# A change to a kernel

A Trainium2 kernel in Tile for eight cores. Each change is traced through the code before it is run; then its result is given, and at the end why.

## The inputs

From the reference program:

~~~python
D_MODEL = 1024
BATCH = 1
SEQ = 256
DEPTH = 2
N_MIXERS = 2
N_SSM_LAYERS = (DEPTH + 1) // 2
N_ATTN_LAYERS = DEPTH // 2
SSM_WIDTH = D_MODEL
SSM_GROUP = 16
SSM_GROUPS = SSM_WIDTH // SSM_GROUP
SSM_STATE = 64
DT_MIN = 1e-3
DT_MAX = 1e-1
HEAD_DIM = 128
N_HEADS = D_MODEL // HEAD_DIM
ATTN_WIDTH = N_HEADS * HEAD_DIM
ROT_DIM = HEAD_DIM // 4
ROPE_THETA = 500000.0
MOBA_BLOCK = 256
MOBA_TOPK = 3
Q_CHUNK = 128
NORM_EPS = 1e-6
kernel_name = "hybrid_s5_moba_interleaved"
~~~

The reference program's inputs, by name, type and shape, before any split over the cores:

~~~text
x: bfloat16 [1, 256, 1024]
norm_g: bfloat16 [2, 1024]
ssm_w_in: bfloat16 [1, 1024, 2048]
ssm_a_re: bfloat16 [1, 64, 64]
ssm_a_im: bfloat16 [1, 64, 64]
ssm_log_dt: bfloat16 [1, 64]
ssm_b_re: bfloat16 [1, 64, 64, 16]
ssm_b_im: bfloat16 [1, 64, 64, 16]
ssm_c_re: bfloat16 [1, 64, 16, 64]
ssm_c_im: bfloat16 [1, 64, 16, 64]
ssm_d: bfloat16 [1, 1024]
ssm_w_glu: bfloat16 [1, 1024, 1024]
ssm_b_glu: bfloat16 [1, 1024]
ssm_w_out: bfloat16 [1, 1024, 1024]
attn_w_in: bfloat16 [1, 1024, 4096]
attn_q_gain: bfloat16 [1, 128]
attn_k_gain: bfloat16 [1, 128]
attn_w_out: bfloat16 [1, 1024, 1024]
~~~

## The kernel

This version passes the check below.

~~~python
import math
from concourse import mybir
import concourse.bass as bass
A = mybir.AluOpType
AF = mybir.ActivationFunctionType
F32 = mybir.dt.float32
BF = mybir.dt.bfloat16
HF = mybir.dt.float16
I32 = mybir.dt.int32
X = mybir.AxisListType.X
EPS = 1e-6
MAGIC = 12582912.0
TWO_PI = 6.2831845
T = 4
NCH = 256 // T
HC = NCH // 2
NP = T + 1
def input_shard_spec():
    S = ("core_a", "core_b", "hbm")
    return {
        "x": (None, None, S),
        "norm_g": (None, S),
        "ssm_a_re": (None, S, None),
        "ssm_a_im": (None, S, None),
        "ssm_log_dt": (None, S),
        "ssm_b_re": (None, S, None, None),
        "ssm_b_im": (None, S, None, None),
        "ssm_c_re": (None, S, None, None),
        "ssm_c_im": (None, S, None, None),
        "ssm_d": (None, S),
        "ssm_w_glu": (None, None, S),
        "ssm_b_glu": (None, S),
        "ssm_w_out": (None, None, S),
        "attn_w_out": (None, None, S),
    }
def bc(ap, axis, shape):
    return ap.unsqueeze(axis).broadcast_to(shape)
def kernel(tc, ins, outs):
    nc = tc.nc
    V, S, G, PE, SY = nc.vector, nc.scalar, nc.gpsimd, nc.tensor, nc.sync
    out = outs[0]
    D = mybir.DependencyInfo(mybir.DependencyClass.Sync, mybir.DependencyReason.DATA)
    with tc.sbuf_pool(name="sb", bufs=1) as sb, tc.psum_pool(name="ps", bufs=1) as pp:
        def st(name, shape, dt=F32):
            return sb.tile(shape, dt, name=name)
        def pt(name, shape, tag, dt=F32):
            return pp.tile(shape, dt, name=name, tag="b%d" % tag)
        def ex(name, dt=HF):
            return [st(name + str(b), [128, 8, 128], dt) for b in range(2)]
        x_all, y_all, y2_all, h_all, o_all, f_all = ex("x_all"), ex("y_all"), ex("y2_all"), ex("h_all"), ex("o_all"), ex("f_all", BF)
        ssx_all = st("ssx_all", [128, 8, 2])
        ssh_all = [st("ssh_all%d" % b, [128, 8, 1]) for b in range(2)]
        shared = [t[:] for t in x_all + y_all + y2_all + h_all + o_all + f_all + ssh_all] + [ssx_all[:]]
        with tc.manual_schedule(), tc.collective(replica_groups=[list(range(8))], sems=15, shared_outs=shared) as cc:
            seq = [0]
            def gather(dst, src, repeat="R p f -> S p R f", sizes=None):
                n = seq[0]
                seq[0] += 1
                cc.remote_dma_broadcast_einops(dst, src, remote_sem=cc.sems[n], repeat=repeat, sizes=sizes)
                trig = cc.last_trigger
                cc.wait_inc(cc.sems[n], 16, acquire=[dst])
                return trig
            def gather_rows(dst, src):
                return gather(dst, src, "R (q k) f -> S (R q) k f", {"k": 8})
            def after(ins_, trg):
                tc.add_manual_dep(ins_.ins, trg.ins.name, D, reason="after send")
            def groups4(name):
                return ins[name][0].rearrange("(i g) p -> (g p) i", g=2)
            ldt, mk = st("ldt", [1, 8], BF), st("mk", [1, 2, 128], BF)
            x_nat = st("x_nat", [128, 2, 128], BF)
            ng = st("ng", [128, 2], BF)
            lib, lrb = st("lib", [128, 4], BF), st("lrb", [128, 4], BF)
            Bn = [st("Bn%d" % r, [128, 4, 16], BF) for r in range(2)]
            def load_b(eng, r):
                eng.dma_start(out=Bn[r][:], in_=ins["ssm_b_im" if r else "ssm_b_re"][0].rearrange("(i g) p c -> (g p) i c", g=2))
            S.preload_act_table_set("exp_and_others")
            SY.dma_start(out=lrb[:], in_=groups4("ssm_a_re"))
            S.dma_start(out=x_nat[:], in_=ins["x"][0].rearrange("(b p) n -> p b n", p=128))
            S.dma_start(out=lib[:], in_=groups4("ssm_a_im"))
            S.dma_start(out=ldt[:], in_=ins["ssm_log_dt"][:, :])
            S.dma_start(out=ng[:], in_=ins["norm_g"].rearrange("l p -> p l"))
            pid = SY.partition_id()
            w_u, w_z = ([st("w_%s%d" % (n, j), [128, 4, 128], BF) for j in range(2)] for n in "uz")
            wsrc = ins["ssm_w_in"][0].rearrange("(p k) (h n) -> p h k n", p=128, h=2)
            def load_win(t, h, j):
                return SY.dma_start(out=t[j][:], in_=wsrc[:, h, 4 * j:4 * j + 4, bass.ds(pid * 128, 128)])
            Cn = [st("Cn%d" % r, [128, 64], BF) for r in range(2)]
            for j in range(2):
                load_win(w_u, 0, j)
            load_b(SY, 1)
            load_b(SY, 0)
            db, bg = st("db", [128, 1], BF), st("bg", [128, 1], BF)
            SY.dma_start(out=db[:], in_=ins["ssm_d"].rearrange("l p -> p l"))
            SY.dma_start(out=bg[:], in_=ins["ssm_b_glu"].rearrange("l p -> p l"))
            wrm = st("wrm", [128, 512], BF)
            V.memset(wrm[:], 0.0)
            ident, idh = st("ident", [128, 128], BF), st("idh", [128, 128], HF)
            V.memset(ident[:], 1.0)
            rfi, pos, pcol = st("rfi", [128, 16]), st("pos", [128, 2]), st("pcol", [128, 2], I32)
            cst, rf = st("cst", [128, 16]), st("rf", [128, 16])
            V.memset(cst[:, 9:10], -math.log(2 * math.pi))
            V.memset(mk[:], 0.0)
            for g in range(2):
                V.memset(mk[:, g, 64 * g:64 * g + 64], 1.0)
            kmp, kmr = st("kmp", [128, NP]), st("kmr", [128, NCH])
            G.affine_select(out=ident[:], in_=ident[:], compare_op=A.is_equal, fill=0.0, base=0,
                            pattern=[[-1, 128]], channel_multiplier=1)
            G.iota(rfi[:], pattern=[[1, 16]], base=0, channel_multiplier=0, allow_small_or_imprecise_dtypes=True)
            G.iota(pos[:], pattern=[[128, 2]], base=0, channel_multiplier=1, allow_small_or_imprecise_dtypes=True)
            G.iota(kmp[:], pattern=[[1, NP]], base=0, channel_multiplier=0, allow_small_or_imprecise_dtypes=True)
            G.iota(kmr[:], pattern=[[T, NCH]], base=0, channel_multiplier=0, allow_small_or_imprecise_dtypes=True)
            G.iota(pcol[:, 0:1], pattern=[[0, 1]], base=0, channel_multiplier=1)
            for r, n in ((0, "ssm_c_re"), (1, "ssm_c_im")):
                G.dma_start(out=Cn[r][:], in_=ins[n][0].rearrange("g c p -> (g c) p"))
            S.activation(rf[:], rfi[:], AF.Exp, scale=-math.log(500000.0) / 16.0, bias=cst[:, 9:10])
            ra, rt = st("ra", [128, 2, 2, 16]), st("rt", [128, 2, 16])
            for b in range(2):
                G.tensor_scalar(ra[:, 1, b], rf[:], pos[:, b:b + 1], None, op0=A.mult)
            G.tensor_scalar(rt[:], ra[:, 1], MAGIC, MAGIC, op0=A.add, op1=A.subtract)
            G.tensor_tensor(ra[:, 1], ra[:, 1], rt[:], op=A.subtract)
            V.memset(cst[:, 0:4], math.e)
            V.memset(cst[:, 4:8], -0.5)
            V.memset(cst[:, 8:9], math.pi / 2)
            V.memset(cst[:, 10:11], EPS / 2)
            V.tensor_copy(idh[:], ident[:])
            W = [st("W%d" % r, [128, T, 4, 2, 16], BF) for r in range(2)]
            tb = [st("tb%d" % b, [128, 2, 128], HF) for b in range(2)]
            cmask = st("cmask", [128, 128], BF)
            Vt = st("Vt", [128, NP, 2, 4, 2, 16], BF)
            Kl = st("Kl", [128, T, 32], BF)
            MT = st("MT", [128, 2, 4, NCH])
            Sb = st("Sb", [128, 2, 4, NCH + 2], BF)
            mag = st("mag", [128, NP, 4])
            for r in range(2):
                V.memset(W[r][:], 0.0)
            V.memset(mag[:, 0], 1.0)
            def warm(t, n):
                for _ in range(n):
                    PE.matmul(t[:], wrm[:, 0:128], wrm[:], start=True, stop=True)
            def bank(name, tag, n):
                t = pt(name, [128, 512], tag)
                warm(t, n)
                return t[:, 0:128]
            V.memset(Sb[:, :, :, 0:2], 0.0)
            V.memset(Vt[:], 0.0)
            dt_, lrdt, phi, t0, t1, den, rden, ivr, ivi = (st("sm%d" % j, [128, 4])[:] for j in range(9))
            u_ps = [pt("u_ps%d" % b, [128, 512], 4 + b) for b in range(2)]
            warm(u_ps[0], 5)
            xt_ps = pt("xt_ps", [128, 2, 128], 0, BF)
            dt_ps = pt("dt_ps", [128, 4], 1)
            xg = [st("xg%d" % b, [128, 128], HF) for b in range(2)]
            ssx = st("ssx", [128, 2])
            scr, scr2 = st("scr", [128, 128], BF), st("scr2", [128, 128], BF)
            for b in range(2):
                PE.transpose(xt_ps[:, b], x_nat[:, b], ident[:])
            for g in range(2):
                PE.matmul(dt_ps[:], mk[:, g], ldt[:].rearrange("o (i g) -> o g i", g=2)[:, g], start=(g == 0), stop=(g == 1))
            S.activation(dt_, dt_ps[:], AF.Exp)
            S.preload_act_table_set("trig_and_small")
            for b in range(2):
                V.scalar_tensor_tensor(scr2[:], x_nat[:, b], 1.0, x_nat[:, b], op0=A.mult, op1=A.mult, accum_out=ssx[:, b:b + 1])
            trig = gather(ssx_all[:], ssx[:])
            rs0, rs0b, pmask = st("rs0", [128, 4]), st("rs0b", [128, 2]), st("pmask", [128, 2])
            V.tensor_scalar(phi, lib[:], 1.0 / (2 * math.pi), None, op0=A.mult)
            V.tensor_tensor(den, lrb[:], lrb[:], op=A.mult)
            V.tensor_tensor(lrdt, lrb[:], dt_, op=A.mult)
            V.tensor_tensor(phi, phi, dt_, op=A.mult)
            V.tensor_tensor(t1, lib[:], lib[:], op=A.mult)
            V.tensor_scalar(t0, phi, MAGIC, MAGIC, op0=A.add, op1=A.subtract)
            V.tensor_tensor(den, den, t1, op=A.add)
            V.tensor_tensor(phi, phi, t0, op=A.subtract)
            V.reciprocal(rden, den)
            G.tensor_tensor(mag[:, 1], cst[:, 0:4], lrdt, op=A.pow)
            angp, angpt = st("angp", [128, 2, NP, 4]), st("angpt", [128, NP, 4])
            angr, angrt = st("angr", [128, 2, 4, NCH]), st("angrt", [128, 4, NCH])
            abp = st("abp", [128, 2, NP, 4])
            rotb = st("rotb", [128, 2, 4, NCH], BF)
            rcs = st("rcs", [128, 2, 2, 16])
            V.tensor_tensor(angp[:, 1], bc(phi, 1, [128, NP, 4]), bc(kmp[:], 2, [128, NP, 4]), op=A.mult)
            V.tensor_tensor(ivr, lrb[:], rden, op=A.mult)
            V.tensor_scalar(angpt[:], angp[:, 1], MAGIC, MAGIC, op0=A.add, op1=A.subtract)
            V.tensor_tensor(ivi, lib[:], rden, op=A.mult)
            V.tensor_tensor(angp[:, 1], angp[:, 1], angpt[:], op=A.subtract)
            V.tensor_scalar(xg[0][:], xt_ps[:, 0], ng[:, 0:1], None, op0=A.mult)
            V.tensor_tensor(mag[:, 2], mag[:, 1], mag[:, 1], op=A.mult)
            V.tensor_scalar(xg[1][:], xt_ps[:, 1], ng[:, 0:1], None, op0=A.mult)
            V.tensor_tensor(mag[:, 3:5], mag[:, 1:3], bc(mag[:, 2], 1, [128, 2, 4]), op=A.mult)
            V.tensor_reduce(rs0[:, 0:2], ssx_all[:].rearrange("p r b -> p b r"), axis=X, op=A.add)
            V.tensor_scalar(rs0b[:], rs0[:, 0:2], 1.0 / 1024, EPS, op0=A.mult, op1=A.add)
            gather_rows(x_all[0][:], xg[0][:])
            gather_rows(x_all[1][:], xg[1][:])
            ngf = st("ngf", [128, 1])
            G.tensor_copy(ngf[:], ng[:, 1:2])
            for j in range(2):
                after(load_win(w_z, 1, j), trig)
            w_glu, w_out, w_ao = (st(n, [128, 8, 128], BF) for n in ("w_glu", "w_out", "w_ao"))
            w_at = [st("w_at%d" % q, [128, 8, 2, 128], BF) for q in range(2)]
            asrc = ins["attn_w_in"][0].rearrange("(p k) (q n) -> p q k n", p=128, q=4)
            def load_wat(q, k0=0, k1=8):
                return SY.dma_start(out=w_at[q // 2][:, k0:k1, q % 2], in_=asrc[:, q, k0:k1, bass.ds(pid * 128, 128)])
            SY.dma_start(out=w_glu[:], in_=ins["ssm_w_glu"][0].rearrange("(p k) n -> p k n", p=128))
            gb = st("gb", [128, 2, 128], BF)
            SY.dma_start(out=gb[:, 0], in_=ins["attn_q_gain"][:, :].broadcast_to([128, 128]))
            SY.dma_start(out=gb[:, 1], in_=ins["attn_k_gain"][:, :].broadcast_to([128, 128]))
            SY.dma_start(out=w_out[:], in_=ins["ssm_w_out"][0].rearrange("(p k) n -> p k n", p=128))
            load_wat(0)
            load_wat(1)
            load_wat(2)
            def sincos(dst, ang):
                S.activation(ang[:, 0], ang[:, 1], AF.Abs)
                S.activation(dst[:, 1], ang[:, 1], AF.Sin, scale=TWO_PI)
                S.activation(dst[:, 0], ang[:, 0], AF.Sin, scale=-TWO_PI, bias=cst[:, 8:9])
            sincos(abp, angp)
            mgr, mgi = st("mgr", [128, NP, 4]), st("mgi", [128, NP, 4])
            f1, f2, sF = (st(n, [128, 2, NP, 4]) for n in ("f1", "f2", "sF"))
            Fk = [st("Fk%d" % r, [128, T, 4], BF) for r in range(2)]
            shF = [128, 2, NP, 4]
            G.tensor_tensor(rs0[:, 2:4], rs0b[:], cst[:, 4:6], op=A.pow)
            G.tensor_tensor(angr[:, 1], bc(phi, 2, [128, 4, NCH]), bc(kmr[:], 1, [128, 4, NCH]), op=A.mult)
            V.tensor_tensor(mgr[:], mag[:], bc(ivr, 1, [128, NP, 4]), op=A.mult)
            V.tensor_tensor(mgi[:], mag[:], bc(ivi, 1, [128, NP, 4]), op=A.mult)
            V.tensor_scalar(pcol[:, 1:2], pcol[:, 0:1], 4, 1, op0=A.logical_shift_right, op1=A.bitwise_and)
            V.tensor_tensor(f1[:], abp[:], bc(mgr[:], 1, shF), op=A.mult)
            V.tensor_tensor(f2[:], abp[:], bc(mgi[:], 1, shF), op=A.mult)
            V.tensor_copy(pmask[:, 1:2], pcol[:, 1:2])
            V.tensor_tensor(sF[:, 0], f1[:, 0], f2[:, 1], op=A.add)
            V.tensor_tensor(sF[:, 1], f1[:, 1], f2[:, 0], op=A.subtract)
            V.tensor_scalar(pmask[:, 0:1], pmask[:, 1:2], -1.0, 1.0, op0=A.mult, op1=A.add)
            for r in range(2):
                V.tensor_tensor(Fk[r][:], sF[:, r, 1:], sF[:, r, 0:T], op=A.subtract)
            shW = [128, T, 4, 16]
            wt = [st("wt%d" % j, shW, BF) for j in range(4)]
            Bb = [bc(Bn[r][:], 1, shW) for r in range(2)]
            Fb = [bc(Fk[r][:], 3, shW) for r in range(2)]
            def wcomb(r, op):
                for g in range(2):
                    P0 = slice(64 * g, 64 * g + 64)
                    V.tensor_tensor(W[r][P0, :, :, g], wt[2 * r][P0], wt[2 * r + 1][P0], op=op)
            G.tensor_tensor(wt[2][:], Bb[1], Fb[0], op=A.mult)
            G.tensor_tensor(wt[3][:], Bb[0], Fb[1], op=A.mult)
            V.tensor_tensor(wt[0][:], Bb[0], Fb[0], op=A.mult)
            V.tensor_tensor(wt[1][:], Bb[1], Fb[1], op=A.mult)
            V.tensor_scalar(angrt[:], angr[:, 1], MAGIC, MAGIC, op0=A.add, op1=A.subtract)
            wcomb(0, A.subtract)
            V.tensor_tensor(abp[:], abp[:], bc(mag[:], 1, [128, 2, NP, 4]), op=A.mult)
            wcomb(1, A.add)
            G.tensor_tensor(angr[:, 1], angr[:, 1], angrt[:], op=A.subtract)
            u_n = [st("u_n%d" % b, [128, 128], HF) for b in range(2)]
            uT = st("uT", [128, NCH, T], HF)
            W_ps = [pt("W_ps%d" % r, [128, T, 128], 2 + r, BF) for r in range(2)]
            Wt = [st("Wt%d" % r, [128, T, 128], BF) for r in range(2)]
            uT_ps = [pt("uT_ps%d" % b, [128, 128], 1 if b else 7, HF) for b in range(2)]
            def proj(b):
                for k in range(8):
                    PE.matmul(u_ps[b][:, 0:128], x_all[b][:, k], w_u[k // 4][:, k % 4], start=(k == 0), stop=(k == 7))
            def unorm(b):
                S.activation(u_n[b][:], u_ps[b][:, 0:128], AF.Copy, scale=rs0[:, 2 + b:3 + b])
            def utrans(b):
                PE.transpose(uT_ps[b][:], u_n[b][:], idh[:])
            def ucopy(b):
                S.copy(uT[:, HC * b:HC * b + HC].rearrange("p j t -> p (j t)"), uT_ps[b][:])
            def wtrans(r):
                for k in range(T):
                    PE.transpose(W_ps[r][:, k], W[r][:, k].rearrange("p i g c -> p (i g c)"), ident[:])
            Cm = [st("Cm%d" % r, [128, 2, 64], BF) for r in range(2)]
            C_ps = pt("C_ps", [128, 2, 4, 2, 16], 6, BF)
            Cc = [st("Cc%d" % r, [128, 4, 16], BF) for r in range(3)]
            xg2 = st("xg2", [128, 2, 128])
            def cmask2(r):
                for g in range(2):
                    S.activation(Cm[r][:, g], Cn[r][:], AF.Copy, scale=pmask[:, g:g + 1])
            cmask2(0)
            warm(u_ps[0], 9)
            proj(0)
            unorm(0)
            cmask2(1)
            proj(1)
            unorm(1)
            for r in range(2):
                PE.transpose(C_ps[:, r].rearrange("p i g c -> p (i g c)"), Cm[r][:].rearrange("p g q -> p (g q)"), ident[:])
            utrans(0)
            wtrans(0)
            utrans(1)
            wtrans(1)
            warm(u_ps[0], 2)
            for r in range(2):
                for g in range(2):
                    P0 = slice(64 * g, 64 * g + 64)
                    S.copy(Cc[r][P0], C_ps[P0, r, :, g])
            for g in range(2):
                P0 = slice(64 * g, 64 * g + 64)
                S.activation(Cc[2][P0], C_ps[P0, 0, :, g], AF.Copy, scale=-1.0)
            ucopy(0)
            ucopy(1)
            sincos(rotb, angr)
            V.tensor_copy(Wt[0][:], W_ps[0][:])
            V.tensor_copy(Wt[1][:], W_ps[1][:])
            shV = [128, NP, 4, 16]
            vt = [st("vt%d" % j, shV, BF) for j in range(4)]
            Ab = [bc(abp[:, r], 3, shV) for r in range(2)]
            Cb = [bc(Cc[r][:], 1, shV) for r in range(3)]
            V.tensor_tensor(vt[0][:], Cb[0], Ab[0], op=A.mult)
            V.tensor_tensor(vt[1][:], Cb[1], Ab[1], op=A.mult)
            dbf, dd, hb, zh = st("dbf", [128, 1]), st("dd", [128, 128], BF), st("hb", [128, 1]), st("zh", [128, 2])
            G.tensor_tensor(vt[2][:], Cb[1], Ab[0], op=A.mult)
            G.tensor_tensor(vt[3][:], Cb[2], Ab[1], op=A.mult)
            G.tensor_copy(dbf[:], db[:])
            for r in (1, 0):
                for g in range(2):
                    P0 = slice(64 * g, 64 * g + 64)
                    G.tensor_tensor(Vt[P0, :, r, :, g], vt[3 if r else 0][P0], vt[2 if r else 1][P0], op=A.subtract)
            G.tensor_scalar(zh[:], rs0[:, 2:4], 0.5, None, op0=A.mult)
            G.tensor_scalar(hb[:], bg[:], 0.5, None, op0=A.mult)
            Xp = [pt("Xp%d" % i, [128, 2, NCH], (6, 4, 5, 2)[i]) for i in range(4)]
            for r in range(2):
                for t in range(T):
                    for i in range(4):
                        R = slice(32 * i, 32 * i + 32)
                        PE.matmul(Xp[i][:, r], Wt[r][R, T - 1 - t], uT[R, :, t], start=(t == 0), stop=(t == T - 1),
                                  tile_position=(32 * i, 0))
            Pt = [st("Pt%d" % r, [128, 4, NCH], BF) for r in range(2)]
            r1, r2 = st("r1", [128, 2, 4, NCH], BF), st("r2", [128, 2, 4, NCH], BF)
            Xs = [st("Xs%d" % i, [128, 2, NCH], BF) for i in range(3)]
            for i in range(3):
                S.copy(Xs[i][:], Xp[i][:])
            for i in (3, 0, 1, 2):
                src = Xp[i] if i == 3 else Xs[i]
                V.tensor_tensor(r1[:, :, i], src[:], bc(rotb[:, 0, i], 1, [128, 2, NCH]), op=A.mult)
                V.tensor_tensor(r2[:, :, i], src[:], bc(rotb[:, 1, i], 1, [128, 2, NCH]), op=A.mult)
            S.activation(xg2[:], xt_ps[:], AF.Copy, scale=ngf[:])
            S.copy(MT[:], mag[:, T].unsqueeze(1).unsqueeze(3).broadcast_to([128, 2, 4, NCH]))
            V.tensor_tensor(Pt[0][:], r1[:, 0], r2[:, 1], op=A.add)
            V.tensor_tensor(Pt[1][:], r1[:, 1], r2[:, 0], op=A.subtract)
            V.memset(MT[:, :, :, 0:1], 0.0)
            Rs = [st("Rs%d" % r, [128, 4, NCH], BF) for r in range(2)]
            for r in range(2):
                V.tensor_tensor_scan(Rs[r][:].rearrange("p i j -> p (i j)"), MT[:, r].rearrange("p i j -> p (i j)"),
                                     Pt[r][:].rearrange("p i j -> p (i j)"), initial=0.0, op0=A.mult, op1=A.add)
            q1, q2 = st("q1", [128, 2, 4, NCH], BF), st("q2", [128, 2, 4, NCH], BF)
            for r in range(2):
                V.tensor_tensor(q1[:, r], Rs[r][:], rotb[:, 0], op=A.mult)
                V.tensor_tensor(q2[:, r], Rs[r][:], rotb[:, 1], op=A.mult)
            V.tensor_tensor(Sb[:, 0, :, 2:], q1[:, 0], q2[:, 1], op=A.subtract)
            V.tensor_tensor(Sb[:, 1, :, 2:], q1[:, 1], q2[:, 0], op=A.add)
            z_ps = [pt("z_ps%d" % b, [128, 128], 7 if b else 1) for b in range(2)]
            zt, sz = ([st(n + str(b), [128, 128], d) for b in range(2)] for n, d in (("zt", F32), ("sz", HF)))
            for b in range(2):
                for k in range(8):
                    PE.matmul(z_ps[b][:], x_all[b][:, k], w_z[k // 4][:, k % 4], start=(k == 0), stop=(k == 7))
            sincos(rcs, ra)
            S.preload_act_table_set("gelu_apprx_tanh_and_others")
            S.activation(dd[:], ident[:], AF.Copy, scale=dbf[:])
            for b in range(2):
                G.memset(tb[b][:], 0.0)
            G.memset(cmask[:], 0.0)
            G.affine_select(out=cmask[:], in_=cmask[:], compare_op=A.is_ge, fill=-1e30, base=0,
                            pattern=[[-1, 128]], channel_multiplier=1)
            ctab, stab = st("ctab", [128, 2, 2, 128]), st("stab", [128, 2, 2, 2, 16])
            for b in range(2):
                for h in range(2):
                    shp = [128, 2, 16]
                    G.tensor_tensor(ctab[:, b, :, 16 * h:16 * h + 16], gb[:, :, 16 * h:16 * h + 16], bc(rcs[:, 0, b], 1, shp), op=A.mult)
                    G.tensor_tensor(stab[:, b, :, h], gb[:, :, 16 - 16 * h:32 - 16 * h], bc(rcs[:, 1, b], 1, shp), op=A.mult)
            G.tensor_scalar(stab[:, :, :, 0], stab[:, :, :, 0], -1.0, None, op0=A.mult)
            for b in range(2):
                G.tensor_copy(ctab[:, b, :, 32:], gb[:, :, 32:])
            y_ps = [bank("y_ps%d" % b, 3 + b, (1 - b) * 5).rearrange("p (j t) -> p j t", t=T) for b in range(2)]
            K_ps = pt("K_ps", [128, T, 32], 6)
            for i in range(4):
                R = slice(32 * i, 32 * i + 32)
                for r in range(2):
                    PE.matmul(K_ps[R], W[r][:, 0, i].rearrange("p g c -> p (g c)"),
                              Vt[:, 0:T, r, i].rearrange("p k g c -> p k (g c)"),
                              start=(r == 0), stop=(r == 1), tile_position=(0, 32 * i))
            S.copy(Kl[:], K_ps[:])
            for b in range(2):
                S.activation(zt[b][:], z_ps[b][:], AF.Tanh, scale=zh[:, b:b + 1])
            yT = [st("yT%d" % b, [128, 128], HF) for b in range(2)]
            for b in range(2):
                J = slice(HC * b, HC * b + HC)
                PE.matmul(y_ps[b][:], dd[:], uT[:, J], start=True, stop=False)
                for k in range(T):
                    for i in range(4):
                        R = slice(32 * i, 32 * i + 32)
                        PE.matmul(y_ps[b][R, :, k:T], Kl[R, k], uT[R, J, 0:T - k], start=False, stop=False,
                                  tile_position=(32 * i, 32 * i))
            for b in range(2):
                for t in range(T):
                    for r in range(2):
                        for i in range(4):
                            R = slice(32 * i, 32 * i + 32)
                            PE.matmul(y_ps[b][R, :, t], Vt[:, t + 1, r, i].rearrange("p g c -> p (g c)"),
                                      Sb[:, r, i, 1 + HC * b:1 + HC * b + HC],
                                      start=False, stop=(r == 1 and t == T - 1), tile_position=(0, 32 * i))
            for b in range(2):
                act = S.activation(yT[b][:], y_ps[b][:].rearrange("p j t -> p (j t)"), AF.Gelu_apprx_tanh)
                gather_rows(y_all[b][:], yT[b][:])
            after(load_wat(3, 0, 4), act)
            sT_ps = pt("sT_ps", [128, 2, 128], 2, HF)
            szT = st("szT", [128, 2, 128], HF)
            wz = [st("wz%d" % b, [128, 128]) for b in range(2)]
            for b in range(2):
                V.tensor_scalar(zt[b][:], zt[b][:], 1.0, rs0[:, 2 + b:3 + b], op0=A.add, op1=A.mult)
                V.tensor_tensor(sz[b][:], z_ps[b][:], zt[b][:], op=A.mult)
                PE.transpose(sT_ps[:, b], sz[b][:], idh[:])
            S.activation(szT[:], sT_ps[:], AF.Copy, scale=0.25)
            for b in range(2):
                V.tensor_tensor(wz[b][:], yT[b][:], szT[:, b], op=A.mult)
            g_ps = [bank("g_ps%d" % b, 5 * b, (1 - b) * 5) for b in range(2)]
            th, y2 = ([st(n + str(b), [128, 128], d) for b in range(2)] for n, d in (("th", F32), ("y2", HF)))
            for b in range(2):
                for k in range(8):
                    PE.matmul(g_ps[b][:], w_glu[:, k], y_all[b][:, k], start=(k == 0), stop=(k == 7))
                act = S.activation(th[b][:], g_ps[b][:], AF.Tanh, scale=0.5, bias=hb[:])
                V.scalar_tensor_tensor(y2[b][:], th[b][:], 1.0, wz[b][:], op0=A.add, op1=A.mult)
                gather_rows(y2_all[b][:], y2[b][:])
            after(load_wat(3, 4, 8), act)
            S.preload_act_table_set("exp_and_others")
            h_ps = [bank("h_ps%d" % b, 6 - 4 * b, (1 - b) * 5) for b in range(2)]
            hn_ps = [pt("hn_ps%d" % b, [128, 128], 3 + b) for b in range(2)]
            hg = [st("hg%d" % b, [128, 128], HF) for b in range(2)]
            h_nat = [st("h_nat%d" % b, [128, 128]) for b in range(2)]
            ssh = [st("ssh%d" % b, [128, 1]) for b in range(2)]
            def hT(b):
                for k in range(8):
                    PE.matmul(h_ps[b][:], w_out[:, k], y2_all[b][:, k], start=(k == 0), stop=(k == 7))
                V.scalar_tensor_tensor(hg[b][:], h_ps[b][:], ng[:, 1:2], xg2[:, b], op0=A.mult, op1=A.add)
                gather_rows(h_all[b][:], hg[b][:])
            def hN(b):
                for k in range(8):
                    PE.matmul(hn_ps[b][:], y2_all[b][:, k], w_out[:, k], start=(k == 0), stop=(k == 7))
            def hS(b):
                V.tensor_tensor(h_nat[b][:], hn_ps[b][:], x_nat[:, b], op=A.add)
                S.activation(scr[:], h_nat[b][:], AF.Square, accum_out=ssh[b][:])
                gather(ssh_all[b][:], ssh[b][:])
            hT(0)
            hN(0)
            hS(0)
            hT(1)
            hN(1)
            hS(1)
            def two(name, shape, dt=F32):
                return [st(name + str(b), shape, dt) for b in range(2)]
            k_ps = [pt("k_ps%d" % b, [128, 128], (1, 0)[b]) for b in range(2)]
            q_ps = [pt("q_ps%d" % b, [128, 128], (7, 5)[b]) for b in range(2)]
            vz_ps = [[None, None], [None, None]]
            mx, nm, lsum, rl, rv = (two(n, [128, 1]) for n in ("mx", "nm", "lsum", "rl", "rv"))
            pin, pw = st("pin", [128, 6]), st("pw", [128, 6])
            def col(t, j):
                return t[:, j:j + 1]
            rq, rk, hf = ([col(pw, j) for j in js] for js in ((2, 4), (0, 3), (1, 5)))
            m4 = [col(pin, 1), col(pin, 5)]
            ss = st("ss", [128, 6])
            ms = two("ms", [128, 8])
            sqs = [two("sqs%d" % b, [128, 128], BF) for b in range(2)]
            raw, dg = two("raw", [128, 2, 128], HF), two("dg", [128, 128], HF)
            qkT = two("qkT", [128, 2, 128], HF)
            vn, zt2, zu2, sz2 = two("vn", [128, 128], HF), two("zt2", [128, 128]), two("zu2", [128, 128]), two("sz2", [128, 128], HF)
            p = two("p", [128, 256], HF)
            szT2 = two("szT2", [128, 128], HF)
            pT = two("pT", [128, 2, 128], HF)
            oz = two("oz", [128, 128], HF)
            fin = two("fin", [128, 128], BF)
            s_ps = [None, None]
            def mmk(b):
                for k in range(8):
                    PE.matmul(k_ps[b][:], h_all[b][:, k], w_at[0][:, k, 1], start=(k == 0), stop=(k == 7))
            def mmq(b):
                for k in range(8):
                    PE.matmul(q_ps[b][:], h_all[b][:, k], w_at[0][:, k, 0], start=(k == 0), stop=(k == 7))
            def mmv(b, j):
                for k in range(8):
                    PE.matmul(vz_ps[b][j][:], h_all[b][:, k], w_at[1][:, k, j], start=(k == 0), stop=(k == 7))
            def stats(b):
                S.activation(ms[b][:], ssh_all[b][:, :, 0], AF.Identity, scale=1.0 / 256, bias=cst[:, 10:11], accum_out=m4[b])
            def square(b, j):
                c = (2, 4)[b] if j == 0 else (0, 3)[b]
                return S.activation(sqs[b][j][:], (k_ps if j else q_ps)[b][:], AF.Square, accum_out=col(ss, c))
            def norm(b, j):
                c = (2, 4)[b] if j == 0 else (0, 3)[b]
                V.scalar_tensor_tensor(col(pin, c), m4[b], 32 * EPS, col(ss, c), op0=A.mult, op1=A.add)
            def powers(j):
                G.tensor_tensor(pw[:, j:j + 2], pin[:, j:j + 2], cst[:, 4:6], op=A.pow)
            def rope(b, j):
                src = (k_ps if j else q_ps)[b]
                V.tensor_tensor(raw[b][:, j], src[:], ctab[:, b, j], op=A.mult)
                V.tensor_tensor(tb[b][:, j, 0:32].rearrange("p (h e) -> p h e", h=2), src[:, 0:32].rearrange("p (h e) -> p h e", h=2)[:, ::-1], stab[:, b, j], op=A.mult)
            def kdiag(b):
                V.tensor_scalar(dg[b][:], idh[:], rk[b], 128.0 ** 0.5, op0=A.mult, op1=A.mult)
            def trans(b, j):
                t = pt("t_ps%d%d" % (b, j), [128, 128], 3 + j)
                m = dg[b] if j else idh
                PE.matmul(t[:], raw[b][:, j], m[:], start=True, stop=False)
                PE.matmul(t[:], tb[b][:, j], m[:], start=False, stop=True)
                if b and j:
                    V.tensor_copy(qkT[b][:, j], t[:])
                else:
                    S.copy(qkT[b][:, j], t[:])
            def vgate(b):
                S.activation(vn[b][:], vz_ps[b][0][:], AF.Copy, scale=rv[b][:])
            def rvs(b):
                G.tensor_scalar(rv[b][:], hf[b], 2.0, None, op0=A.mult)
            def zgate(b):
                S.activation(zt2[b][:], vz_ps[b][1][:], AF.Tanh, scale=hf[b])
                G.tensor_scalar(zu2[b][:], zt2[b][:], 1.0, hf[b], op0=A.add, op1=A.mult)
            def recl(b):
                V.reciprocal(rl[b][:], lsum[b][:])
            def ztrans(b):
                V.scalar_tensor_tensor(sz2[b][:], zu2[b][:], rl[b][:], vz_ps[b][1][:], op0=A.mult, op1=A.mult)
            def ztrans2(b):
                zT_ps[b] = pt("zT_ps%d" % b, [128, 128], (6, 2)[b], HF)
                PE.transpose(zT_ps[b][:], sz2[b][:], idh[:])
                S.copy(szT2[b][:], zT_ps[b][:])
            def scores(b):
                n = 128 * (b + 1)
                s_ps[b] = pt("s_ps%d" % b, [128, 256], 1 - b)
                PE.matmul(s_ps[b][:, n - 128:n], ident[:], cmask[:], start=True, stop=False)
                PE.matmul(s_ps[b][:, n - 128:n], qkT[b][:, 0], qkT[b][:, 1], start=False, stop=True)
                if b:
                    PE.matmul(s_ps[b][:, 0:128], qkT[b][:, 0], qkT[0][:, 1], start=True, stop=True)
            def rowmax(b):
                n = 128 * (b + 1)
                V.tensor_reduce(mx[b][:], s_ps[b][:, 0:n], axis=X, op=A.max)
            def rownm(b):
                V.tensor_scalar(nm[b][:], mx[b][:], rq[b], -1.0, op0=A.mult, op1=A.mult)
            def expo(b):
                n = 128 * (b + 1)
                S.activation(p[b][:, 0:n], s_ps[b][:, 0:n], AF.Exp, scale=rq[b], bias=nm[b][:], accum_out=lsum[b][:])
            def soft(b):
                pT_ps = pt("pT_ps%d" % b, [128, 2, 128], 3 + b, HF)
                for kb in range(b + 1):
                    PE.transpose(pT_ps[:, kb], p[b][:, 128 * kb:128 * kb + 128], idh[:])
                if b:
                    S.copy(pT[b][:], pT_ps[:])
                else:
                    V.tensor_copy(pT[b][:, 0:1], pT_ps[:, 0:1])
            o_ps, zT_ps = [None, None], [None, None]
            def outbank(b, n):
                o_ps[b] = bank("o_ps%d" % b, (7, 5)[b], n)
            def outmm(b):
                for kb in range(b + 1):
                    PE.matmul(o_ps[b][:], vn[kb][:], pT[b][:, kb], start=(kb == 0), stop=(kb == b))
            def outgate(b):
                V.tensor_tensor(oz[b][:], o_ps[b][:], szT2[b][:], op=A.mult)
                gather_rows(o_all[b][:], oz[b][:])
            mmk(0)
            stats(0)
            square(0, 1)
            mmq(0)
            norm(0, 1)
            powers(0)
            rope(0, 1)
            square(0, 0)
            mmk(1)
            norm(0, 0)
            stats(1)
            act = square(1, 1)
            after(SY.dma_start(out=w_ao[:], in_=ins["attn_w_out"][0].rearrange("(p k) n -> p k n", p=128)), act)
            mmq(1)
            rope(0, 0)
            norm(1, 1)
            powers(2)
            square(1, 0)
            kdiag(0)
            rope(1, 1)
            norm(1, 0)
            rvs(0)
            powers(4)
            vz_ps[0][1] = pt("z_ps20", [128, 128], 6)
            mmv(0, 1)
            trans(0, 0)
            trans(0, 1)
            rope(1, 0)
            kdiag(1)
            vz_ps[1][1] = pt("z_ps21", [128, 128], 2)
            mmv(1, 1)
            scores(0)
            zgate(0)
            trans(1, 0)
            rowmax(0)
            trans(1, 1)
            rownm(0)
            vz_ps[0][0] = pt("v_ps20", [128, 128], 7)
            mmv(0, 0)
            rvs(1)
            zgate(1)
            expo(0)
            scores(1)
            vz_ps[1][0] = pt("v_ps21", [128, 128], 5)
            mmv(1, 0)
            vgate(0)
            rowmax(1)
            recl(0)
            rownm(1)
            vgate(1)
            expo(1)
            ztrans(0)
            soft(0)
            outbank(0, 3)
            ztrans2(0)
            outmm(0)
            soft(1)
            recl(1)
            ztrans(1)
            outgate(0)
            outbank(1, 2)
            ztrans2(1)
            outmm(1)
            outgate(1)
            for b in range(2):
                f_ps = bank("f_ps%d" % b, 1 - b, (3, 1)[b])
                for k in range(8):
                    PE.matmul(f_ps[:], o_all[b][:, k], w_ao[:, k], start=(k == 0), stop=(k == 7))
                V.tensor_tensor(fin[b][:], f_ps[:], h_nat[b][:], op=A.add)
                gather(f_all[b][:], fin[b][:])
                SY.dma_start(out=out[0, 128 * b:128 * b + 128, :], in_=f_all[b][:].rearrange("p r n -> p (r n)"))
~~~

## The check

Each version is built for the chip and then run in the instruction-level simulator with its race detector on. The run must end, and the outputs must be finite and agree with the reference within bounds. A version can fail by a data race, a semaphore race, a deadlock, NaN or inf, wrong values, a read of memory that it has not written, or a refusal by the build. The simulator fills memory that was never written with NaN and refuses most reads of bytes that still belong to an earlier tile. Tile gives a tile its slot at its first write; tiles of one tag take their slots in the order in which the code first writes them, while other ready work may be reordered; a deadlock over slots is found when the kernel is built. The race detector takes semaphore waits and drains, with what follows from them, as order. Queue order serves between TensorE's matmuls and transposes, except in the row-tile case below; on another engine it does not order a compute instruction's write after an earlier compute instruction's read, whatever the distance. It also counts as data races, when nothing orders them, two engines on one PSUM bank and 32-partition quadrant, reads included; two matmuls from different row tiles of one tiling mode into one bank and quadrant; and two Pool instructions in which different Q7 cores both read or both write the same 16 partitions, the cores being counted from each operand's start partition. A wait on an engine's compute instruction covers its earlier compute instructions. Most reads of SBUF or PSUM bytes last written under another tensor's name are refused, padding included.

## Change 1, to the kernel above

~~~diff
--- before.py
+++ after.py
@@ -126,10 +126,10 @@
             W = [st("W%d" % r, [128, T, 4, 2, 16], BF) for r in range(2)]
             tb = [st("tb%d" % b, [128, 2, 128], HF) for b in range(2)]
             cmask = st("cmask", [128, 128], BF)
-            Vt = st("Vt", [128, NP, 2, 4, 2, 16], BF)
+            Vt = st("Vt", [128, T, 2, 4, 2, 16], BF)
             Kl = st("Kl", [128, T, 32], BF)
             MT = st("MT", [128, 2, 4, NCH])
-            Sb = st("Sb", [128, 2, 4, NCH + 2], BF)
+            Q = [st("Q%d" % j, [128, 2, 4, NCH + 2], BF) for j in range(2)]
             mag = st("mag", [128, NP, 4])
             for r in range(2):
                 V.memset(W[r][:], 0.0)
@@ -141,7 +141,8 @@
                 t = pt(name, [128, 512], tag)
                 warm(t, n)
                 return t[:, 0:128]
-            V.memset(Sb[:, :, :, 0:2], 0.0)
+            for j in range(2):
+                V.memset(Q[j][:, :, :, 0:2], 0.0)
             V.memset(Vt[:], 0.0)
             dt_, lrdt, phi, t0, t1, den, rden, ivr, ivi = (st("sm%d" % j, [128, 4])[:] for j in range(9))
             u_ps = [pt("u_ps%d" % b, [128, 512], 4 + b) for b in range(2)]
@@ -174,7 +175,7 @@
             angp, angpt = st("angp", [128, 2, NP, 4]), st("angpt", [128, NP, 4])
             angr, angrt = st("angr", [128, 2, 4, NCH]), st("angrt", [128, 4, NCH])
             abp = st("abp", [128, 2, NP, 4])
-            rotb = st("rotb", [128, 2, 4, NCH], BF)
+            rotb = st("rotb", [128, 3, 4, NCH], BF)
             rcs = st("rcs", [128, 2, 2, 16])
             V.tensor_tensor(angp[:, 1], bc(phi, 1, [128, NP, 4]), bc(kmp[:], 2, [128, NP, 4]), op=A.mult)
             V.tensor_tensor(ivr, lrb[:], rden, op=A.mult)
@@ -295,9 +296,9 @@
             sincos(rotb, angr)
             V.tensor_copy(Wt[0][:], W_ps[0][:])
             V.tensor_copy(Wt[1][:], W_ps[1][:])
-            shV = [128, NP, 4, 16]
+            shV = [128, T, 4, 16]
             vt = [st("vt%d" % j, shV, BF) for j in range(4)]
-            Ab = [bc(abp[:, r], 3, shV) for r in range(2)]
+            Ab = [bc(abp[:, r, 1:], 3, shV) for r in range(2)]
             Cb = [bc(Cc[r][:], 1, shV) for r in range(3)]
             V.tensor_tensor(vt[0][:], Cb[0], Ab[0], op=A.mult)
             V.tensor_tensor(vt[1][:], Cb[1], Ab[1], op=A.mult)
@@ -327,7 +328,10 @@
                 src = Xp[i] if i == 3 else Xs[i]
                 V.tensor_tensor(r1[:, :, i], src[:], bc(rotb[:, 0, i], 1, [128, 2, NCH]), op=A.mult)
                 V.tensor_tensor(r2[:, :, i], src[:], bc(rotb[:, 1, i], 1, [128, 2, NCH]), op=A.mult)
-            S.activation(xg2[:], xt_ps[:], AF.Copy, scale=ngf[:])
+            C0 = st("C0", [128, 2, 4, 2, 16], BF)
+            S.copy(C0[:, 0], C_ps[:, 0])
+            S.activation(C0[:, 1], C_ps[:, 1], AF.Copy, scale=-1.0)
+            S.activation(rotb[:, 2], angr[:, 1], AF.Sin, scale=-TWO_PI)
             S.copy(MT[:], mag[:, T].unsqueeze(1).unsqueeze(3).broadcast_to([128, 2, 4, NCH]))
             V.tensor_tensor(Pt[0][:], r1[:, 0], r2[:, 1], op=A.add)
             V.tensor_tensor(Pt[1][:], r1[:, 1], r2[:, 0], op=A.subtract)
@@ -336,45 +340,33 @@
             for r in range(2):
                 V.tensor_tensor_scan(Rs[r][:].rearrange("p i j -> p (i j)"), MT[:, r].rearrange("p i j -> p (i j)"),
                                      Pt[r][:].rearrange("p i j -> p (i j)"), initial=0.0, op0=A.mult, op1=A.add)
-            q1, q2 = st("q1", [128, 2, 4, NCH], BF), st("q2", [128, 2, 4, NCH], BF)
-            for r in range(2):
-                V.tensor_tensor(q1[:, r], Rs[r][:], rotb[:, 0], op=A.mult)
-                V.tensor_tensor(q2[:, r], Rs[r][:], rotb[:, 1], op=A.mult)
-            V.tensor_tensor(Sb[:, 0, :, 2:], q1[:, 0], q2[:, 1], op=A.subtract)
-            V.tensor_tensor(Sb[:, 1, :, 2:], q1[:, 1], q2[:, 0], op=A.add)
+                V.tensor_tensor(Q[0][:, r, :, 2:], Rs[r][:], rotb[:, 0], op=A.mult)
+                V.tensor_tensor(Q[1][:, r, :, 2:], Rs[r][:], rotb[:, 1 + r], op=A.mult)
             z_ps = [pt("z_ps%d" % b, [128, 128], 7 if b else 1) for b in range(2)]
             zt, sz = ([st(n + str(b), [128, 128], d) for b in range(2)] for n, d in (("zt", F32), ("sz", HF)))
             for b in range(2):
                 for k in range(8):
                     PE.matmul(z_ps[b][:], x_all[b][:, k], w_z[k // 4][:, k % 4], start=(k == 0), stop=(k == 7))
+            K_ps = pt("K_ps", [128, T, 32], 0)
+            for i in range(4):
+                R = slice(32 * i, 32 * i + 32)
+                for k in range(T):
+                    for r in range(2):
+                        PE.matmul(K_ps[R, k], W[r][:, k, i].rearrange("p g c -> p (g c)"), C0[:, r, i].rearrange("p g c -> p (g c)"),
+                                  start=(r == 0), stop=(r == 1), tile_position=(0, 32 * i))
+            S.activation(dd[:], ident[:], AF.Copy, scale=dbf[:])
             sincos(rcs, ra)
+            S.copy(Kl[:], K_ps[:])
             S.preload_act_table_set("gelu_apprx_tanh_and_others")
-            S.activation(dd[:], ident[:], AF.Copy, scale=dbf[:])
             for b in range(2):
                 G.memset(tb[b][:], 0.0)
             G.memset(cmask[:], 0.0)
             G.affine_select(out=cmask[:], in_=cmask[:], compare_op=A.is_ge, fill=-1e30, base=0,
                             pattern=[[-1, 128]], channel_multiplier=1)
-            ctab, stab = st("ctab", [128, 2, 2, 128]), st("stab", [128, 2, 2, 2, 16])
-            for b in range(2):
-                for h in range(2):
-                    shp = [128, 2, 16]
-                    G.tensor_tensor(ctab[:, b, :, 16 * h:16 * h + 16], gb[:, :, 16 * h:16 * h + 16], bc(rcs[:, 0, b], 1, shp), op=A.mult)
-                    G.tensor_tensor(stab[:, b, :, h], gb[:, :, 16 - 16 * h:32 - 16 * h], bc(rcs[:, 1, b], 1, shp), op=A.mult)
-            G.tensor_scalar(stab[:, :, :, 0], stab[:, :, :, 0], -1.0, None, op0=A.mult)
-            for b in range(2):
-                G.tensor_copy(ctab[:, b, :, 32:], gb[:, :, 32:])
             y_ps = [bank("y_ps%d" % b, 3 + b, (1 - b) * 5).rearrange("p (j t) -> p j t", t=T) for b in range(2)]
-            K_ps = pt("K_ps", [128, T, 32], 6)
-            for i in range(4):
-                R = slice(32 * i, 32 * i + 32)
-                for r in range(2):
-                    PE.matmul(K_ps[R], W[r][:, 0, i].rearrange("p g c -> p (g c)"),
-                              Vt[:, 0:T, r, i].rearrange("p k g c -> p k (g c)"),
-                              start=(r == 0), stop=(r == 1), tile_position=(0, 32 * i))
-            S.copy(Kl[:], K_ps[:])
             for b in range(2):
                 S.activation(zt[b][:], z_ps[b][:], AF.Tanh, scale=zh[:, b:b + 1])
+            S.activation(xg2[:], xt_ps[:], AF.Copy, scale=ngf[:])
             yT = [st("yT%d" % b, [128, 128], HF) for b in range(2)]
             for b in range(2):
                 J = slice(HC * b, HC * b + HC)
@@ -384,18 +376,27 @@
                         R = slice(32 * i, 32 * i + 32)
                         PE.matmul(y_ps[b][R, :, k:T], Kl[R, k], uT[R, J, 0:T - k], start=False, stop=False,
                                   tile_position=(32 * i, 32 * i))
-            for b in range(2):
-                for t in range(T):
-                    for r in range(2):
+            for n, (r, q) in enumerate(((0, Q[0][:, 0]), (1, Q[1][:, 0]), (1, Q[0][:, 1]), (0, Q[1][:, 1]))):
+                for b in range(2):
+                    for t in range(T):
                         for i in range(4):
                             R = slice(32 * i, 32 * i + 32)
-                            PE.matmul(y_ps[b][R, :, t], Vt[:, t + 1, r, i].rearrange("p g c -> p (g c)"),
-                                      Sb[:, r, i, 1 + HC * b:1 + HC * b + HC],
-                                      start=False, stop=(r == 1 and t == T - 1), tile_position=(0, 32 * i))
+                            PE.matmul(y_ps[b][R, :, t], Vt[:, t, r, i].rearrange("p g c -> p (g c)"),
+                                      q[:, i, 1 + HC * b:1 + HC * b + HC],
+                                      start=False, stop=(n == 3 and t == T - 1), tile_position=(0, 32 * i))
             for b in range(2):
                 act = S.activation(yT[b][:], y_ps[b][:].rearrange("p j t -> p (j t)"), AF.Gelu_apprx_tanh)
                 gather_rows(y_all[b][:], yT[b][:])
             after(load_wat(3, 0, 4), act)
+            ctab, stab = st("ctab", [128, 2, 2, 128]), st("stab", [128, 2, 2, 2, 16])
+            for b in range(2):
+                for h in range(2):
+                    shp = [128, 2, 16]
+                    G.tensor_tensor(ctab[:, b, :, 16 * h:16 * h + 16], gb[:, :, 16 * h:16 * h + 16], bc(rcs[:, 0, b], 1, shp), op=A.mult)
+                    G.tensor_tensor(stab[:, b, :, h], gb[:, :, 16 - 16 * h:32 - 16 * h], bc(rcs[:, 1, b], 1, shp), op=A.mult)
+            G.tensor_scalar(stab[:, :, :, 0], stab[:, :, :, 0], -1.0, None, op0=A.mult)
+            for b in range(2):
+                G.tensor_copy(ctab[:, b, :, 32:], gb[:, :, 32:])
             sT_ps = pt("sT_ps", [128, 2, 128], 2, HF)
             szT = st("szT", [128, 2, 128], HF)
             wz = [st("wz%d" % b, [128, 128]) for b in range(2)]
~~~

### Trace

1. The diff, hunk by hunk.
- `Vt` loses a power (NP=5 to T=4). `Sb` becomes two tiles `Q[0]`, `Q[1]`, each [128,2,4,66] BF, with their own zero columns 0:2.
- `rotb` grows to three planes. `shV` goes to T, and `Ab` starts at power 1.
- The `xg2` activation leaves its place. `C0`, two ScalarE reads of `C_ps`, and `rotb[:, 2]` come in there.
- `q1`, `q2` and the two combines go; four products go straight into `Q`.
- `K_ps` moves from tag 6 to tag 0, is issued earlier and uses `W[r][:, k, i]` with `C0`. `dd` and the `Kl` copy move up.
- `ctab` and `stab` move after the `y_all` gathers. `xg2` now follows the `zt` Tanh pair.
- The state matmuls run over four (r, q) pairs.

2. Powers in `Vt`. Before, `PE.matmul` read `Vt[:, t + 1, r, i]` with powers 0..4. Now `Ab = bc(abp[:, r, 1:], 3, shV)` holds powers 1..4, and the read is `Vt[:, t, r, i]`. For t=0 that is power 1, for t=2 power 3, for t=3 power 4. `abp[:, r, 1:]` is [128,4,4] and broadcasts to [128,4,4,16], equal to `shV`. The index shift agrees.

3. Is the state sum the same? Before: S0 = R0·cos − R1·sin and S1 = R1·cos + R0·sin. Now `Q[0][:, r]` is Rr·cos, `Q[1][:, 0]` is R0·`rotb[:, 1]` = R0·sin, and `Q[1][:, 1]` is R1·`rotb[:, 2]` with scale −TWO_PI, hence −R1·sin. The pairs (0,Q00), (1,Q10), (1,Q01), (0,Q11) give V0·(R0cos − R1sin) + V1·(R0sin + R1cos). Equal, apart from BF rounding at other places.

4. Source of `rotb[:, 2]`: `angr[:, 1]` is the wrapped angle. `sincos` writes `angr[:, 0]` by Abs and leaves plane 1 alone. The set `trig_and_small` is still selected there, since the gelu preload comes later. `Q` columns 0:2 are zeroed by `V.memset(Q[j][:, :, :, 0:2], 0.0)` and 2:66 written by the products. The reads are 1..32 for b=0 and 33..64 for b=1, all inside 66 and all written.

5. Is `K_ps` still the same kernel? Before: `W[r][:, 0, i]` against `Vt` of power k. Now `W[r][:, k, i]`, where F_k is (A^(k+1) − A^k) times the inverse, that is A^k·F_0, against C at power 0. From `vt[0]` − `vt[1]` and `vt[3]` − `vt[2]` at A=1, V0 = Cre and V1 = −Cim. `C0[:, 0]` is a copy and `C0[:, 1]` has scale −1.0. Off-block entries of `C_ps` are zero, because `Cm[r][:, g]` carries `pmask[:, g]`. The values close.

6. Flags in `K_ps`: for quadrant i and tap k, r=0 has start and r=1 adds at once; the next tap's start clears bits, not data, over bank × quadrant, as the Trainium skill's PSUM page states. No group is open then. The tiles are (0, 32i), one row tile, outputs on different quadrants. Clean. In `y_ps`, `dd` starts all 128 partitions and everything later accumulates; the last matmul has n=3, t=3 with stop. Clean.

7. The new reads of `C_ps`: does its bank still belong to it? `C_ps = pt("C_ps", ..., 6, BF)` and `Xp[0]` is also tag 6, from `(6, 4, 5, 2)[i]`, with bufs=1. `Xp[0]` is first written by the first matmul of the loop over r, t, i. Before, the last readers of `C_ps` were the `Cc` copies, all ahead of that matmul. Now `S.copy(C0[:, 0], C_ps[:, 0])` and the `C0[:, 1]` activation come after the matmuls and after `S.copy(Xs[i][:], Xp[i][:])`.
The release of `C_ps` depends on all its accessors, the `C0` pair included. In written order, PE holds the first `Xp[0]` matmul until `C_ps` is released; ScalarE holds `Xs[0]` until `Xp[0]` has been summed; the `C0` pair stands behind `Xs[0]` on ScalarE. That is a cycle: Xp[0] → C0 → Xs[0] → Xp[0].

8. Could a reordering open the cycle? The `C0` copies need only `C_ps`, written long before, so a scheduler free to pull ready work forward could issue them ahead of `Xs[0]`. The whole body, however, stands in `tc.manual_schedule()`, and its hand-placed `preload_act_table_set` calls and `warm` matmuls suit engine queues kept as written. What that context does with ready work is not printed, so this escape stays open but unlikely.

9. Tag 0: `xt_ps` is tag 0 and its last reader is `S.activation(xg2[:], xt_ps[:], ...)`. That now stands after `S.copy(Kl[:], K_ps[:])`, while `K_ps` has become tag 0. PE's first `K_ps` matmul waits for `xt_ps` to be released, which waits for `xg2`, which stands behind the `Kl` copy on ScalarE, which waits for `K_ps`. A second cycle of the same shape, again broken only if `xg2` is pulled forward.

10. Remaining moves. `ctab` and `stab` are read first in `rope(0, 1)`, long after their new writers; `rcs` is written by `sincos(rcs, ra)` before the gelu preload. `dd` reads `dbf`, written by GpSimd earlier. `Kl` is written before the `y_ps` matmuls. GpSimd touches no PSUM in the new lines. `g_ps0` at tag 0 follows the `Kl` read. These close.

11. Weighing. The arithmetic, indices and PSUM flags hold. Two tiles are read, in written order, after the next tile of their tag must be written and consumed: `C_ps` against `Xp[0]`, then `xt_ps` against `K_ps`. The first is met first, and with the written order kept, the build finds the slot deadlock. The one doubt is whether ready ScalarE work is moved forward inside `manual_schedule`; then both cycles dissolve and nothing else is seen to fail. Forecast: deadlock over the slot of tag 6.

Verdict before the run: it deadlocks (chance of passing: 30 in 100).

### Result

The version deadlocked.

~~~text
concourse.bass_interp.DeadlockException: Deadlock detected!
Tile Xp0_419 (needed by I-423, InstMatmult from kernel.py::320) is waiting for a slot of tag 'b6' of pool 'ps' (bufs=1); all of that tag's slots are held by C_ps_337.
If the tiles on a line above must be live at the same time, raise bufs= for their tag or give some of them another tag.
Core 0, ins I-424, InstMatmult from kernel.py::320 deadlocked waiting for instruction I-423, InstMatmult from kernel.py::320 to start in instruction I-424
Core 0, ins I-425, InstMatmult from kernel.py::320 deadlocked waiting for instruction I-424, InstMatmult from kernel.py::320 to start in instruction I-425
Core 0, ins I-430, InstMatmult from kernel.py::320 deadlocked waiting for instruction I-426, InstMatmult from kernels/tile_own_8
~~~

## Trying a fix

Step 7 found it: `Xp0_419`, needed by matmul I-423, waits for the only slot of tag 'b6', held by `C_ps_337`, because of the late `C0` reads. Reading `C_ps` earlier frees it. Step 9's same slip needs `K_ps` off tag 0; tag 6 is free after `Xs[0]`.

~~~diff
--- before.py
+++ after.py
@@ -292,4 +292,7 @@
                 P0 = slice(64 * g, 64 * g + 64)
                 S.activation(Cc[2][P0], C_ps[P0, 0, :, g], AF.Copy, scale=-1.0)
+            C0 = st("C0", [128, 2, 4, 2, 16], BF)
+            S.copy(C0[:, 0], C_ps[:, 0])
+            S.activation(C0[:, 1], C_ps[:, 1], AF.Copy, scale=-1.0)
             ucopy(0)
             ucopy(1)
@@ -329,7 +332,4 @@
                 V.tensor_tensor(r1[:, :, i], src[:], bc(rotb[:, 0, i], 1, [128, 2, NCH]), op=A.mult)
                 V.tensor_tensor(r2[:, :, i], src[:], bc(rotb[:, 1, i], 1, [128, 2, NCH]), op=A.mult)
-            C0 = st("C0", [128, 2, 4, 2, 16], BF)
-            S.copy(C0[:, 0], C_ps[:, 0])
-            S.activation(C0[:, 1], C_ps[:, 1], AF.Copy, scale=-1.0)
             S.activation(rotb[:, 2], angr[:, 1], AF.Sin, scale=-TWO_PI)
             S.copy(MT[:], mag[:, T].unsqueeze(1).unsqueeze(3).broadcast_to([128, 2, 4, NCH]))
@@ -348,5 +348,5 @@
                 for k in range(8):
                     PE.matmul(z_ps[b][:], x_all[b][:, k], w_z[k // 4][:, k % 4], start=(k == 0), stop=(k == 7))
-            K_ps = pt("K_ps", [128, T, 32], 0)
+            K_ps = pt("K_ps", [128, T, 32], 6)
             for i in range(4):
                 R = slice(32 * i, 32 * i + 32)
~~~

All `C_ps` readers now precede the `Xp` matmuls, and `K_ps` waits only for `Xp[0]`, whose reader `Xs[0]` is earlier. `xt_ps` keeps tag 0 until `xg2`, ahead of `g_ps0`; `h_ps0` takes tag 6 after the `Kl` copy. The pool gains no slot. A remaining risk is a fault in the reordered products or the moved tables that the deadlock hid, though the values and flags check out. Chance of passing: 88 in 100.

The patched version passed the check.

The run confirms that the two changes, the earlier `C0` reads and `K_ps` on tag 6, pass together; the version was not run on a chip. The patch cures the fault. It gives up `K_ps` on tag 0 and puts two copies ahead of `ucopy(0)`, which the `Xp` matmuls need. The tag hunk was not tested alone. "needs `K_ps` off tag 0" is too strong: `xg2` written before the `K_ps` matmuls would also do. "waits only for `Xp[0]`" holds for the slot; the operands `W` and `C0` count too.

## Why change 1 failed

A tile's slot in a bufs=1 tag passes to the next tile after the last access to the tile that holds it. Under `manual_schedule` a reader must therefore not stand, in the written order of its own engine, behind work that waits for that next tile. The rule comes from Tile's slot release and from the written order that `manual_schedule` keeps on each engine. In the passing kernel the `Cc` copies, written before the first `Xp` matmul, were the last readers of `C_ps`.

On a chip. The build stops while the instructions are being ordered, so no program exists and nothing reaches a chip.

The trace in hindsight. Step 7 decided it, with the tag and the two tiles that the message names. Step 8 left open whether `manual_schedule` keeps ScalarE's written order; the deadlock shows that the `C0` reads were not pulled ahead of the `Xs` copies to break the cycle. Step 9's second cycle, `xt_ps` against `K_ps` on tag 0, stands later in the written order than the reported stop, so it was not tested. The patched version lacks it, since `K_ps` is on tag 6 and `xg2` reads `xt_ps` before `g_ps0` takes tag 0. Its pass also bears out steps 2 to 6: the regrouped state sum is unchanged there, and `K_ps` keeps its arithmetic, with only its tag and the place of the `C0` copies changed.

To carry over. When a change adds or moves an access to a tile in a bufs=1 tag under `manual_schedule`, check whether that access stands, in the written order of its own engine, behind work that waits, directly or through other engines, for the tag's next tile.
